# A change to a kernel

A Trainium2 kernel in raw Bass. Each change is traced through the code before it is run; then its result is given, and at the end why.

## The inputs

From the reference program:

~~~python
D_MODEL = 1024
BATCH = 1
SEQ = 512
DEPTH = 2
CHUNK = 64
MIX_WIDTH = D_MODEL
ATT_HEADS = 8
ATT_HEAD_DIM = 64
ATT_WIDTH = ATT_HEADS * ATT_HEAD_DIM
LEFT_CHUNKS = 8
BAND = (LEFT_CHUNKS + 1) * CHUNK
REL_CLIP = 256
RET_HEADS = 4
RET_HEAD_DIM = 128
RET_WIDTH = RET_HEADS * RET_HEAD_DIM
SPLIT_WIDTHS = (ATT_WIDTH, ATT_WIDTH, ATT_WIDTH, ATT_WIDTH,
                RET_WIDTH, RET_WIDTH, RET_WIDTH, RET_WIDTH)
IN_WIDTH = sum(SPLIT_WIDTHS)
EPS = 1e-6
ROPE_BASE = 10000.0
NEG_INF = -1e30
DEPTH_2 = 1
D_MIX = D_MODEL
N_MIXERS = 4
GROUP_W = D_MIX // N_MIXERS
HEAD_DIM = 64
N_HEADS_GROUP = GROUP_W // HEAD_DIM
QK_SCALE = HEAD_DIM ** -0.5
POOL_WINDOWS = (2, 4, 8, 16)
POOL_CH = GROUP_W // len(POOL_WINDOWS)
MAX_WINDOW = 16
RWKV_DECAY_LORA = 64
RWKV_A_LORA = 64
RWKV_GATE_LORA = 128
RWKV_COLS = 3 * GROUP_W + RWKV_DECAY_LORA + RWKV_A_LORA + RWKV_GATE_LORA
RWKV_GN_EPS = 64e-5
GLA_GATE_LORA = 16
GLA_GATE_TAU = 16.0
GLA_COLS = 4 * GROUP_W + GLA_GATE_LORA
def setup_inputs(seed=0):
    out = dict(first_inputs(seed))
    for name, value in second_inputs(seed + 1).items():
        if name != "x":
            out[name + "_2"] = value
    return out
def setup_inputs(seed=0):
    import zlib
    import numpy as np
    out = dict(_drawn_inputs(seed))
    spreads = {}
    factors = {'rel_bias': 6.771,
     'pool_b_2': 8.0,
     'rwkv_w2_2': 2.879,
     'rwkv_k_k_2': 15.825,
     'rwkv_ln_w_2': 2.683,
     'rwkv_ln_b_2': 29.314}
    for name, (base, spread) in spreads.items():
        noise = np.random.default_rng([zlib.crc32(name.encode()), seed]).standard_normal(out[name].shape)
        drawn = base * np.exp(spread * noise) if base else spread * noise
        out[name] = __import__('jax').numpy.asarray(drawn.astype(out[name].dtype))
    for name, factor in factors.items():
        out[name] = (out[name] * factor).astype(out[name].dtype)
    return out
~~~

## The kernel

This version passes the check below. Parts that the changes do not touch are left out, as marked.

~~~python
import itertools
import math
from contextlib import ExitStack
import concourse.bass as bass
import numpy as np
from concourse import mybir
F32 = mybir.dt.float32
F32R = mybir.dt.float32r
I32 = mybir.dt.int32
ALU = mybir.AluOpType
ACT = mybir.ActivationFunctionType
AX_X = mybir.AxisListType.X
P = 128
SEQ = 512
D = 1024
KT = D // P
# ... lines 17 to 26 left out
G = 256
# ... lines 28 to 38 left out
FFN_NORM, MIX_NORM, LAST_NORM = (2, 4), 3, 6
MID_NORM = FFN_NORM[0]
GAINS = ("gain0", "gain1", "final norm_ffn1", "norm_mix", "norm_ffn2", "final_gain", "norm_final")
NEXT_NORM = {0: 1, 1: MID_NORM, 2: MIX_NORM, 3: 4, 4: LAST_NORM}
BEFORE_NORM = {b: a for a, b in NEXT_NORM.items()}
TIME_BEFORE = {1: 0, 2: 1, MIX_NORM: 2, 4: MIX_NORM, LAST_NORM: 4}
# ... lines 45 to 63 left out
for _sem, _names in (
        ("rwkv operands by T", "sigma in,a gate in,gate out,key norm,key turned,bonus in,tokA turned,tokB turned"),
        ("rwkv operands by S", "rwkv tanh,rwkv sigmoid,sigma,a gate,g tok,key squares,key spread,rwkv exps,rwkv fades,bonus,tokA,tokB,"
# ... lines 67 to 76 left out
        self.sems, self.count, self.at, self.bank = {}, {}, {}, {}
# ... lines 78 to 86 left out
    def of(self, name, *key):
        if self.known is None:
            return self.sem(name), 1
        name, value = self.known[(name, *key)]
        return self.sem(name), value
# ... lines 92 to 104 left out
    def wait_ge(self, sem, value):
        if value > self.seen.get(sem.name, 0):
            self.seen[sem.name] = value
            self.e.wait_ge(sem, value)
def unit_order(t):
    order = []
    for n in range(2):
        product = lambda g: [t["w_tok"][n, g, u] for u in range(4)]
        order += [t["w_rot"][n, f] for f in range(8)] + product(0) + product(1) + product(2)
        order += [t["w_qk"][n, f] for f in QK_ORDER] + [t["w_ag"][n, f] for f in range(4)]
        order += [t["w_out"][n, g, half, pair] for g, half, pair in OUT_STEPS]
# ... lines 116 to 123 left out
    order += feed_forward(0)
    order += mixer_tiles(0, 1)
    order += mixer_tiles(10, 12, 11, 13) + mixer_group(0)
    order += [t["w_mix_ga"]] + mixer_tiles(14, 16, 15, 17)
    values, projections = mixer_group(1), mixer_tiles(*range(2, 10))
    order += values[0:3] + [projections[0], values[3]] + projections[1:]
    order += [t["w_mix_out"][f] for f in range(KT)] + [t["w_mix_out_rwkv"][u] for u in range(2)]
    return order + feed_forward(1)
class Region:
    def __init__(self, nc, names, at, end):
        self.nc, self.names, self.at, self.end = nc, names, -(-at // 32) * 32, end
    def room(self, name, *shape, dt=F32):
        self.names[name] = self.names.get(name, 0) + 1
        size = -(-int(np.prod(shape)) * 4 // 32) * 32
        assert self.at + size <= self.end, (name, self.at + size, self.end)
        h = self.nc.alloc_sbuf_tensor_at(f"sb_{name}_{self.names[name]}", [P, *shape], dt, offset=self.at)
        self.at += size
        return h[(slice(None),) * (1 + len(shape))]
class Memory:
    def __init__(self, nc, ctx):
        names = {}
        region = lambda at, end: Region(nc, names, at, end)
        stay = region(nc.sbuf_base, nc.sbuf_usable_end // 32 * 32)
        end = stay.end
        self.x = stay.room("x", KT, SEQ)
        self.raw = stay.room("raw", RAW, UNIT)
        self.w_high = stay.room("w_high", SPLIT, UNIT, dt=F32R)
        self.w_low = stay.room("w_low", SPLIT, UNIT, dt=F32R)
        self.cols = stay.room("cols", N_COLS)
        self.shared = stay.room("shared", N_SHARED)
        self.ident = self.shared
        self.ones = stay.room("ones", P)
        self.square = stay.room("square", 2, SEQ)
        self.square_sum = stay.room("square_sum", SEQ)
        self.inv_rms = stay.room("inv_rms", SEQ)
        self.inv_rms_t = stay.room("inv_rms_t", TT)
        self.small = stay.room("small", 256)
        self.mid_gain, self.mid_weight = stay.room("mid_gain", KT), stay.room("mid_weight", KT)
        self.mid_roots = stay.room("mid_roots", 3, TT)
# ... lines 163 to 168 stand in the diff
        phase_at = xg.at
        self.banks = [ctx.enter_context(nc.psum_tensor(f"bank{i}", [P, 512], F32)) for i in range(BANKS)]
# ... lines 171 to 176 stand in the diff
        y_at = r.at
# ... lines 178 to 183 stand in the diff
        m.att = r.room("att", 4, 1280)
        m.decays = r.room("decays", RET_HEADS, SEQ)
        rot_at = r.at
        m.rot = r.room("rot", 4, SEQ)
        m.strips = region(rot_at, end).room("strips", 4, SEQ)
        r = region(att_at, rot_at)
        m.prob, m.probT = r.room("prob", 4, SEQ), r.room("probT", 4, SEQ)
        m.raw_y = r.room("raw_y", 4, SEQ)
        m.inverse = r.room("inverse", SEQ)
        if first:
            r = region(att_at, rot_at)
            m.angle, m.turns, m.pos_f = (r.room(name, SEQ) for name in ("angle", "turns", "pos_f"))
            m.positions = r.room("positions", SEQ, dt=I32)
        over = region(y_at, att_at)
        m.ret_high, m.ret_low, m.att_high, m.att_low = (
            over.room(part, 4, SEQ, dt=F32R) for part in ("ret_high", "ret_low", "att_high", "att_low"))
        m.y = lambda k: ((m.att_high[:, k, :], m.att_low[:, k, :]) if k < 4 else
# ... lines 201 to 207 left out
    def mixers(self, region, rotary_at, xg_at, phase_at, end):
        m = self.mix = Stage()
        r = region(phase_at, end)
# ... lines 211 to 218 left out
        first_at = r.at
# ... lines 220 to 229 left out
        m.near = r.room("near", 4, TT * P)
        m.far = r.room("far", 4, 768)
        m.pad = 16
        r = region(near_at, end)
        m.p_in, m.s2, m.s4 = (r.room(n, 2, SEQ + m.pad) for n in ("p_in", "s2", "s4"))
        m.s8, m.s16 = (r.room(n, SEQ + m.pad) for n in ("s8", "s16"))
        m.window = r.room("window", 2, SEQ)
        m.inv_count = region(rotary_at, xg_at).room("inv_count", 2, SEQ)
        r = region(first_at, second_at)
        m.mixed = r.room("mixed", 8, SEQ)
        m.shifted = r.room("shifted", 2, SEQ)
        r = region(xg_at, phase_at)
        m.kkE, m.rE, m.bI, m.kI = (r.room(n, 2, SEQ) for n in ("kkE", "rE", "bI", "kI"))
        tok_at = r.at
        m.tokA, m.tokB = r.room("tokA", TT, 512), r.room("tokB", TT, 512)
        r = region(tok_at, phase_at)
        m.sigma, m.cum, m.a_gate, m.tmp = (r.room(n, 2, SEQ) for n in ("sigma", "cum", "a_gate", "tmp"))
# ... lines 247 to 252 stand in the diff
        y_at = r.at
        m.Pm, m.A_ak = (r.room(n, k, TT * P)[:, :, 0:TT * CHUNK] for n, k in (("Pm", 4), ("A_ak", 2)))
        m.Gv = r.room("Gv", 4, TT * 64)
        r = region(factors_at, kept_at)
        m.X, m.XT, m.AT = (r.room(n, 4, TT * P)[:, :, 0:TT * CHUNK] for n in ("X", "XT", "AT"))
        at_AT = r.at - 4 * 4 * TT * P
        m.CT = r.room("CT", 2, TT * P)[:, :, 0:TT * CHUNK]
        m.W1 = region(at_AT, kept_at).room("W1", TT, G)
        r = region(y_at, kept_at)
        m.y_high = r.room("y_high", KT, SEQ, dt=F32R)
        m.offset = r.room("offset", TT, G)
        m.y_low = r.room("y_low", KT, SEQ, dt=F32R)
        free_k = flat(m.kI)
        m.S, m.S1, *m.fades = (tiles(free_k[:, n * 256:(n + 1) * 256]) for n in range(4))
        m.U = flat(m.kkE).rearrange("p (a b) -> p a b", b=G)
    def columns(self, name):
        at, n = COLS[name]
        return self.cols[:, at:at + n]
    def col(self, name, i, rows=slice(0, P)):
        if name == GAINS[MID_NORM]:
            return self.mid_gain[:, i:i + 1]
        at = COLS[name][0] + i
        return self.cols[rows, at:at + 1]
    def table(self, name):
        at, n = MIXER[name]
# ... lines 278 to 303 left out
def halves(ap, m, right, dims="p (n c) -> p n c"):
    v = ap.rearrange(dims, c=2 * m) if "t" not in dims else ap.rearrange(dims, t=TT, c=2 * m)
    at = slice(m, 2 * m) if right else slice(0, m)
    return v[:, :, at] if len(v.shape) == 3 else v[:, :, :, at]
def by_halves(whole, left, right, size):
    n = 2 * SEQ // (2 * size)
    both = bass.AP(left.tensor, left.offset, [list(left.ap[0]), [2 * size, n], [right.offset + size - left.offset, 2],
                                              [1, size]])
    return whole.rearrange("p (n s c) -> p n s c", s=2, c=size), both
def head_tile(h):
    return slice(64 * (h % 2), 64 * (h % 2) + 64), h // 2
def near_slot(h):
    return 2 * (h % 2) + h // 2
def blk(i):
    return slice(i * P, (i + 1) * P)
def heads(ap):
    return ap.rearrange("p (h d) -> p h d", d=64)
# ... lines 321 to 326 stand in the diff
    p, of, bank = Engine(e, s), s.of, s.bank
    banks, x = mem.banks, mem.x
    emptied, held, turn, used = [None] * BANKS, set(), [0], [0]
    def take(key, freed_by):
        i = turn[0] % BANKS
        while i in held:
            turn[0] += 1
            i = turn[0] % BANKS
        turn[0] += 1
        if emptied[i]:
            p.wait_ge(*of(*emptied[i]))
        bank[key], emptied[i] = i, freed_by
        return i
    def group(out, pairs, *signal):
        for n, (lhsT, rhs) in enumerate(pairs):
            made = e.matmul(out, lhsT, rhs, start=n == 0, stop=n == len(pairs) - 1)
        if signal:
# ... lines 344 to 358 left out
    def feature_major(key, freed_by, n_units, k_tiles, rhs, made):
        i, k = take(key, freed_by), 0
        held.add(i)
# ... lines 362 to 372 left out
    def feature_steps(key, freed_by, k_tiles, rhs, made):
        i = take(key, freed_by)
        held.add(i)
# ... lines 376 to 409 left out
    def rms_norm(n):
        rms_sums(n)
        rms_spread(n)
    def rms_sums(n):
        p.wait_ge(*of(squares_by(n), n, KT - 1))
        i = take(("rms", n), ("rms root", n))
        for t in range(TT):
            e.matmul(banks[i][:, t:t + 1], mem.square_sum[:, blk(t)], mem.ones[:, 0:1], start=True,
# ... lines 418 to 426 left out
    def last_norm():
        n = LAST_NORM
        i = take(("rms", n), None)
        sums = ((("squares pooled", n, KT - 2), mem.square_sum), (("square", n, KT - 1), mem.square[:, (KT - 1) % 2, :]))
        for k, (made, squares) in enumerate(sums):
            p.wait_ge(*of(*made))
            for t in range(TT):
                last = e.matmul(banks[i][:, t:t + 1], squares[:, blk(t)], mem.ones[:, 0:1], start=k == 0 and t == 0,
# ... lines 435 to 439 left out
    def mid_sums():
        n = MID_NORM
        p.wait_ge(*of("squares pooled", n, KT - 1))
        p.wait_ge(*of("squares weighed", KT - 1))
        i = take(("rms", n), ("mid scaled",))
        for k, sums in enumerate((mem.square_sum, mem.weighed_sum)):
# ... lines 446 to 449 left out
    def mid_spread():
# ... lines 451 to 453 left out
        i = take(("rms spread", MID_NORM), ("rms ready", MID_NORM))
        p.wait_ge(*of("rms side", MID_NORM))
        spread(i, mem.inv_rms_t, "rms spread", MID_NORM)
# ... lines 457 to 461 left out
    def layer(n):
# ... lines 463 to 528 left out
        def values(j, q):
            if q == 0:
                y_bank[0] = take(("values", n, j), ("att out", n, j))
                held.add(y_bank[0])
# ... lines 533 to 542 left out
        def turn_inverses(j):
# ... lines 544 to 548 left out
            else:
                held.add(i)
# ... lines 551 to 578 left out
            for f in two:
                for key in range(4):
                    c = blk((f % 2) * 4 + key)
                    p.wait_ge(*(of("ret low", n, TT - 1) if half else of("att low", n, key)))
                    last = three_passes(banks[out[f]][:, :], (high[:, c], low[:, c]), m.y(4 * half + key),
                                        half == 1 and key == 0, half == 0 and key == 3)
                if f % 2:
                    last.then_inc(*p.up("weights used", i_unit))
                    if not half:
                        p.mark("out", n, f)
                elif not half:
                    last.then_inc(*p.up("out", n, f))
            if not half:
                held.difference_update(out[f] for f in two)
    def feed_forward(w):
        m, n = mem.ffn[w], FFN_NORM[w]
        p.mark("TensorE at", "ffn", w)
# ... lines 596 to 607 stand in the diff
                       lambda k: ("h low", w, k))
    def keep_busy(n):
        i = take(("unread", turn[0]), None)
        for _ in range(n):
            e.matmul(banks[i][:, :], mem.ones, mem.inv_rms, start=True, stop=True)
    def mixers():
        m, n = mem.mix, MIX_NORM
        p.mark("TensorE at", "mixers")
        def projected(name, f, *freed_by):
            feature_major((name, f), freed_by, 1, KT, xg, xg_low(n))
        projected("pool in", 0, "pool in landed", 0)
        projected("pool in", 1, "pool in landed", 1)
        rms_norm(n)
        def pool_outputs():
            for f in range(2):
                for r in (slice(0, 64), slice(64, 128)):
                    i = take(("pool out", f, r.start), ("y pool", f, r.start))
                    p.wait_ge(*of("pooled"))
# ... lines 626 to 722 left out
        def operand_steps():
            yield
            for f in range(2):
                for what, r in (("sigma", slice(0, 64)), ("a gate", slice(64, 128))):
                    i = take((what, f), (what, f))
                    p.wait_ge(*of("rwkv tanh"))
                    group(banks[i][:, :], [(m.lora[r, 0, blk(f)], m.mixed[r, 6, :])], what + " in", f)
            i = take(("key norm",), ("key floored",))
            p.wait_ge(*of("key squares"))
# ... lines 732 to 750 left out
        def fill_gla(n):
# ... lines 752 to 754 left out
            elif n < 6:
# ... lines 756 to 758 left out
                if n == 5:
                    p.mark("xg read", MIX_NORM)
# ... lines 761 to 769 left out
    def inverse(m):
        before_products = ("rE",)
        def gram(what, two, left, right):
            out = [take((what, h), {"AT": ("XT made", 2, h), "X": ("X made", 2, h)}.get(what, (what, h))) for h in two]
            p.wait_ge(*of(*before_products))
            for t in range(TT):
                for c in (0, 1):
                    for h, i in zip(two, out):
# ... lines 778 to 781 left out
                        if t == TT - 1 and c:
                            made.then_inc(*p.up(what + " product", h))
# ... lines 784 to 802 left out
        held.add(bonus)
# ... lines 804 to 874 left out
    def recurrence(m):
# ... lines 876 to 882 left out
        def output_parts():
            for f in range(KT):
                i = take(("mix out", f), ("mix added", f))
                held.add(i)
# ... lines 887 to 899 left out
        for c in range(n_chunks):
# ... lines 901 to 908 left out
            if c % 2 == 0:
                o = take(("rwkv out", t), ("rwkv out landed", t))
                held.add(o)
# ... lines 912 to 945 left out
        for f in range(KT):
            if f % 4 == 0:
                n, high, low = next_unit()
            i = take(("mix last", f), ("out added", MIX_NORM, f))
# ... lines 950 to 971 left out
def vector_engine(e, s, mem, units):
    v, of, x = Engine(e, s), s.of, mem.x
# ... lines 974 to 976 left out
    def tt(out, a, b, op, *signal):
        v.wait_ge(*v.before())
        e.tensor_tensor(out, a, b, op).then_inc(*v.up(*signal))
# ... lines 980 to 982 left out
    def stt(out, a, scalar, b, op0, op1, *signal):
        v.wait_ge(*v.before())
        e.scalar_tensor_tensor(out=out, in0=a, scalar=scalar, in1=b, op0=op0, op1=op1).then_inc(*v.up(*signal))
# ... lines 986 to 988 left out
    def reduce(out, in_, *signal):
        v.wait_ge(*v.before())
        e.tensor_reduce(out, in_, AX_X, ALU.add).then_inc(*v.up(*signal))
    def scan(out, data, *signal):
        v.wait_ge(*v.before())
        e.tensor_tensor_scan(out, mem.table("restart"), data, 0.0, ALU.mult, ALU.add).then_inc(*v.up(*signal))
# ... lines 995 to 1004 left out
    def split_through(end):
        while done[0] < min(end, len(units)):
# ... lines 1007 to 1012 left out
    def use(n=1):
        for _ in range(n):
            split_through(used[0] + SPLIT)
            used[0] += 1
    def xg_low(norm, f):
        v.wait_ge(*of("xg high", norm, f))
        stt(mem.xg_low[:, f, :], x[:, f, :], mem.col(GAINS[norm], f), mem.xg_high[:, f, :].bitcast(F32),
            ALU.mult, ALU.subtract, "xg low", norm, f)
    def sum_squares(norm):
        split_through(used[0] + SPLIT)
        for f in range(1, KT):
            v.wait_ge(*of("square", norm, f))
            tt(mem.square_sum, mem.square_sum, mem.square[:, f % 2, :], ALU.add, "squares added", norm, f)
    def rms_norm(n):
        v.mark("VectorE at norm", n)
        v.wait_ge(*of("rms root", n))
        recip(mem.inv_rms_t, mem.inv_rms_t, "rms side", n)
    def weigh(f):
        v.wait_ge(*of("square", LAST_NORM, f))
        ts(x[:, f, :], x[:, f, :], mem.col(GAINS[LAST_NORM], f), None, ALU.mult, ALU.bypass, *STEP)
    def last_norm():
        n = LAST_NORM
        weigh(KT - 1)
        v.wait_ge(*of("rms root", n))
        recip(mem.inv_rms_t, mem.inv_rms_t, "rms side", n)
        v.wait_ge(*of("rms spread", n))
        for a, b in OUT_PIECES:
            tt(x[:, a:b, :], x[:, a:b, :], over_tiles(bank("rms spread", n)[:, :], b - a), ALU.mult, "normed", a)
    def mid_columns():
        tt(mem.mid_gain, mem.columns("final_gain"), mem.columns("norm_ffn1"), ALU.mult, "mid gain")
        tt(mem.mid_weight, mem.columns("final_gain"), mem.columns("final_gain"), ALU.mult, *STEP)
# ... lines 1044 to 1050 stand in the diff
               "squares weighed", 0)
    def mid_norm():
        n, (inv_mid, squares, inv_ffn) = MID_NORM, (mem.mid_roots[:, k, :] for k in range(3))
        v.mark("VectorE at norm", n)
        v.wait_ge(*of("mid root"))
        recip(inv_mid, inv_mid, *STEP)
        tt(squares, inv_mid, inv_mid, ALU.mult, *STEP)
        tt(squares, bank("rms", n)[:, TT:2 * TT], squares, ALU.mult, "mid scaled")
        v.wait_ge(*of("rms root", n))
        recip(inv_ffn, inv_ffn, *STEP)
        tt(mem.inv_rms_t, inv_mid, inv_ffn, ALU.mult, "rms side", n)
    def layers_normed(f):
        v.wait_ge(*of("mid ready"))
        stt(x[:, f, :], x[:, f, :], mem.col("final_gain", f), mem.inv_mid, ALU.mult, ALU.mult, *STEP)
    def rounded_low(low, value, high, *key):
        v.wait_ge(*of("y high", *key))
        tt(low, value, high.bitcast(F32), ALU.subtract, "y low", *key)
    def added(n, f, factor):
        v.wait_ge(*of("out", n, f))
        stt(x[:, f, :], bank("out", n, f)[:, :], factor, x[:, f, :], ALU.mult, ALU.add, "out added", n, f)
    def output_product(n, n_units, factor):
        for f in range(KT):
            use(n_units)
            added(n, f, factor)
            if NEXT_NORM[n] != LAST_NORM:
                xg_low(NEXT_NORM[n], f)
            elif f:
                weigh(f - 1)
    def rotary_tables():
# ... lines 1080 to 1087 left out
        ts(m.turns, m.angle, 1.0 / TWO_PI, ROUND, ALU.mult, ALU.add, *STEP)
        ts(m.turns, m.turns, ROUND, None, ALU.subtract, ALU.bypass, *STEP)
        for part in (part1, part2, part3):
            stt(m.angle, m.turns, -part, m.angle, ALU.mult, ALU.add, *STEP)
        ts(m.angle, m.angle, math.pi * (1 - 1e-7), -math.pi * (1 - 1e-7), ALU.min, ALU.max, "angle")
    def layer(n):
# ... lines 1094 to 1096 left out
        rms_norm(n)
# ... lines 1098 to 1100 left out
        def rotate(name, pair):
# ... lines 1102 to 1109 left out
            tt(out[:, 2 * pair + 1, :], t1, t2, ALU.add, "rotated", n, name, pair)
# ... lines 1111 to 1150 left out
        def queries(f):
            out = m.qT[:, f, :] if f < 4 else m.kT[:, f - 4, :]
            v.wait_ge(*of("qk", n, f))
            stt(out, bank("qk", n, f)[:, :], -ATT_DIM ** -0.5 if f < 4 else 1.0, mem.inv_rms, ALU.mult, ALU.mult,
# ... lines 1155 to 1175 left out
        def scores(j, q):
# ... lines 1177 to 1179 left out
            for k in range(2):
# ... lines 1181 to 1187 left out
                e.tensor_tensor_reduce(
                    out=m.prob[:, buf, 0:keys], in0=bank("scores", n, h, q)[:, 0:keys],
                    in1=m.strips[:, h % 4, 512 - keys:512], scale=1.0, scalar=3e38, op0=ALU.add, op1=ALU.min,
# ... lines 1191 to 1216 left out
        def att_low(j):
            v.wait_ge(*of("att high", n, j))
            tt(m.att_low[:, j, :], m.raw_y[:, j, :], m.att_high[:, j, :].bitcast(F32), ALU.subtract, "att low", n, j)
        use()
        att_gated(0)
        att_gated(1)
        att_gated(2)
        values(3)
        att_gated(3)
        for j in range(4):
            att_low(j)
        last = len(OUT_STEPS) - 1
        for step, (g, half, pair) in enumerate(OUT_STEPS):
            if 0 < step < last:
                use()
            if not half:
                for f in (4 * g + 2 * pair, 4 * g + 2 * pair + 1):
# ... lines 1234 to 1251 stand in the diff
            v.wait_ge(*of("rms ready", n))
            tt(m.gate[:, b, :], bank("gate", w, f)[:, :], mem.inv_rms, ALU.mult, "gate scaled", w, f)
            v.wait_ge(*of("up", w, f))
            tt(m.up[:, b, :], bank("up", w, f)[:, :], mem.inv_rms, ALU.mult, "up scaled", w, f)
            v.wait_ge(*of("silu", w, f))
            tt(m.up[:, b, :], m.gate[:, b, :], m.up[:, b, :], ALU.mult, "gated", w, f)
            v.wait_ge(*of("h high", w, f))
            tt(m.h_low[:, f, :], m.up[:, b, :], m.h_high[:, f, :].bitcast(F32), ALU.subtract, "h low", w, f)
        output_product(n, 3, 0.5)
    def mixers():
        m, n, small = mem.mix, MIX_NORM, mem.small
        fence("mixers")
        use(2)
        rms_norm(n)
        memset(m.p_in[:, :, 0:m.pad], 0.0, *STEP)
        tt(small[:, 168:170], mem.columns("pool_b"), mem.columns("pool_scale"), ALU.mult, "pool shift")
        v.wait_ge(*of("rms ready", n))
# ... lines 1269 to 1271 left out
        def linear_attention(name, fill, mix):
# ... lines 1273 to 1278 left out
            def logs(n):
# ... lines 1280 to 1282 left out
                if size > 64:
# ... lines 1284 to 1286 left out
                    tt(right, right, last.to_broadcast([P, 2 * nb, size // 2]), ALU.add, *STEP)
# ... lines 1288 to 1331 left out
            def finish():
                squares = groups_of(flat(k2 if name == "hgrn" else mem.square), G)
                v.wait_ge(*of("mixed landed", name, 1))
                tt(squares, y, y, ALU.mult, *STEP)
# ... lines 1336 to 1339 left out
                reduce(ms, split(squares), "mean square", name)
# ... lines 1341 to 1357 left out
        ts(keep_lb, lb, -1.0, 1.0, ALU.mult, ALU.add, *STEP)
        q2, k2, c2, _ = m.operands["hgrn"]
        low = m.E2[0]
        for f in range(2):
# ... lines 1362 to 1369 left out
            ts(c2[:, f, :], c2[:, f, :], keep_lb[:, f:f + 1], lb[:, f:f + 1], ALU.mult, ALU.add, *STEP)
            ts(k2[:, f, :], c2[:, f, :], -1.0, 1.0, ALU.mult, ALU.add, *STEP)
# ... lines 1372 to 1375 left out
        tt(c2, c2, low, ALU.add, *STEP)
        def gla_steps():
# ... lines 1378 to 1382 left out
            for f in range(2):
                v.wait_ge(*of("gla gate", f))
                ts(c2[:, f, :], bank("gla gate", f)[:, :], mem.col("gla_b", f), 0.0, ALU.add, ALU.min, "gla low", f)
            for f in range(2):
                use()
                v.wait_ge(*of("gla q", f))
                stt(q2[:, f, :], bank("gla q", f)[:, :], 0.125, mem.inv_rms, ALU.mult, ALU.mult, "gla q landed", f)
# ... lines 1390 to 1406 left out
        ts(small[:, 100:108], mu, -1.0, 1.0, ALU.mult, ALU.add, "kept")
        def rwkv_steps():
            for f in range(8):
# ... lines 1410 to 1417 left out
                stt(m.mixed[:, f, 1:], shifted[:, 0:SEQ - 1], mem.col("rwkv_mu", f), m.mixed[:, f, 1:],
                    ALU.mult, ALU.add, "rwkv mixed", f)
                yield
        rr, rk, kk, eI = m.mixed[:, 0:2, :], m.mixed[:, 2:4, :], m.bI, m.rE
        def operand_steps():
# ... lines 1423 to 1431 left out
            for f in range(2):
                v.wait_ge(*of("key turned", f))
                stt(kk[:, f, :], rk[:, f, :], mem.col("rwkv_k_k", f), bank("key turned", f)[:, :], ALU.mult, ALU.mult,
# ... lines 1435 to 1440 left out
            stt(m.bI, m.bI, -1.0, eI, ALU.mult, ALU.mult, *STEP)
            yield
            for f in range(2):
                ts(m.tmp[:, f, :], m.a_gate[:, f, :], 1.0, mem.col("rwkv_k_a", f), ALU.subtract, ALU.mult, *STEP)
                stt(rk[:, f, :], m.tmp[:, f, :], 1.0, rk[:, f, :], ALU.add, ALU.mult, *STEP)
                stt(m.sigma[:, f, :], rr[:, f, :], mem.col("rwkv_r_k", f), rk[:, f, :], ALU.mult, ALU.mult, *STEP)
# ... lines 1447 to 1472 left out
    def inverse(m, finish_gla):
        fence("inverse")
        def masked(what, out, h, mask):
            v.wait_ge(*of(what + " product", h))
            tt(chunks(out), chunks(bank(what, h)[:, 0:TT * CHUNK]), over_tiles(mask), ALU.mult, what, h)
        def first_pairs(what, ap, h, mask, *signal):
            v.wait_ge(*of(what + " product", h))
            v.wait_ge(*v.before())
            e.copy_predicated(chunks(ap), over_tiles(mask).bitcast(I32),
                              chunks(bank(what, h)[:, 0:TT * CHUNK])).then_inc(*v.up(*signal))
# ... lines 1483 to 1505 left out
        for size in (2, 4, 8, 16, 32):
            def update(what, ap, right, h):
                part = halves(ap, size, right)
                v.wait_ge(*of(what + " step", size, h))
                tt(part, part, bank(what + " step", size, h)[:, 0:128].rearrange("p (n c) -> p n c", c=size),
                   ALU.add, what + " made", 2 * size, h)
# ... lines 1512 to 1525 left out
    def recurrence(m):
# ... lines 1527 to 1533 left out
        for k, (name, f) in enumerate((name, f) for name in ("hgrn", "gla") for f in range(2)):
            v.wait_ge(*of("y high", name, f))
            stt(m.y_low[:, 2 + k, :], bank("turned y", name, f)[:, :], mem.col(name + "_norm", f), m.y_high[:, 2 + k, :],
                ALU.mult, ALU.subtract, "y low", name, f)
        def add_output(f):
            v.wait_ge(*of("mix out", f))
            tt(x[:, f, :], x[:, f, :], bank("mix out", f)[:, :], ALU.add, "mix added", f)
# ... lines 1541 to 1549 left out
        def finish_tile(t):
            out, squares = out_r[:, t, :], m.U[:, t, :]
# ... lines 1552 to 1557 left out
            tt(squares, out, out, ALU.mult, *STEP)
            reduce(var, heads(squares), "rwkv var", t)
# ... lines 1560 to 1565 left out
            tt(out, out, m.offset[:, t, :], ALU.add, "rwkv gated", t)
# ... lines 1567 to 1572 left out
        for c in range(n_chunks):
            t, r = c // 2, slice(64 * (c % 2), 64 * (c % 2) + 64)
            if c:
                v.wait_ge(*of("carried", c))
                tt(m.U[r, t, :], bank("carried", c)[r, 0:G], m.W1[r, t, :], ALU.add, "U", c)
            next(filler)
            if c < n_chunks - 1:
                v.wait_ge(*of("S step", c))
                tt(m.S1, tiles(bank("S step", c)[:, 0:G]), m.S, ALU.add, *STEP)
# ... lines 1582 to 1596 left out
            pass
        next(finishing[TT - 1])
        for f in range(KT):
            if f % 4 == 0:
                use()
            v.wait_ge(*of("mix last", f))
            tt(x[:, f, :], x[:, f, :], bank("mix last", f)[:, :], ALU.add, "out added", MIX_NORM, f)
            if f:
                xg_low(NEXT_NORM[MIX_NORM], f - 1)
        xg_low(NEXT_NORM[MIX_NORM], KT - 1)
    memset(mem.ones[:, :], 1.0, "ones")
    v.wait_ge(s.loads("columns"), 16)
    split_through(1)
    for f in range(KT):
        xg_low(0, f)
    sum_squares(0)
    mid_columns()
# ... lines 1614 to 1621 stand in the diff
    last_norm()
def scalar_engine(e, s, mem, units, t):
    a, of, x = Engine(e, s), s.of, mem.x
    done, used = [0], [0]
    def bank(*key):
        return mem.banks[s.bank[key]]
    def act(out, in_, *signal, func=ACT.Identity, scale=1.0, bias=0.0, accum=None):
        if a.last:
            a.wait_ge(*a.before())
        e.activation(out, in_, func, bias=bias, scale=scale, accum_out=accum).then_inc(*a.up(*signal))
    STEP = ("ScalarE step",)
    def fence(*key):
        a.mark("ScalarE at", *key)
        for name in ("TensorE at", "VectorE at", "GpSimdE at"):
            if s.known and (name, *key) in s.known:
                a.wait_ge(*of(name, *key))
    def split_through(end):
        while done[0] < min(end, len(units)):
# ... lines 1640 to 1646 left out
    def use(n=1):
        for _ in range(n):
            split_through(used[0] + SPLIT)
            used[0] += 1
    def x_made(norm, f):
        if norm == 0:
            a.wait_ge(s.loads(f"x load {f}"), 16)
        else:
            a.wait_ge(*of("out added", BEFORE_NORM[norm], f))
    def xg_high(norm, f):
        x_made(norm, f)
        if norm:
            a.wait_ge(*of("xg read", norm - 1))
        if norm == MID_NORM:
            a.wait_ge(*of("mid gain"))
        act(mem.xg_high[:, f, :], x[:, f, :], "xg high", norm, f, scale=mem.col(GAINS[norm], f))
    def square(norm, f):
        before = TIME_BEFORE.get(norm)
        x_made(norm, f)
        if before is not None:
            if f == 0:
                a.wait_ge(*of("rms", before))
            elif f == 1:
# ... lines 1670 to 1680 stand in the diff
            square(norm, f)
    def rms_norm(n):
        a.wait_ge(*of("rms", n))
        a.wait_ge(*of("VectorE at norm", n))
        act(mem.inv_rms_t, bank("rms", n)[:, 0:TT], "rms root", n, func=ACT.Sqrt, scale=1.0 / D, bias=EPS)
        a.wait_ge(*of("rms spread", n))
        act(mem.inv_rms, bank("rms spread", n)[:, :], "rms ready", n)
    def mid_norm():
        n, (inv_mid, squares, inv_ffn) = MID_NORM, (mem.mid_roots[:, k, :] for k in range(3))
        a.wait_ge(*of("rms", n))
        a.wait_ge(*of("VectorE at norm", n))
        act(inv_mid, bank("rms", n)[:, 0:TT], "mid root", func=ACT.Sqrt, scale=1.0 / D, bias=EPS)
        a.wait_ge(*of("mid scaled"))
        act(inv_ffn, squares, "rms root", n, func=ACT.Sqrt, scale=1.0 / D, bias=EPS)
        a.wait_ge(*of("rms spread", n))
        act(mem.inv_rms, bank("rms spread", n)[:, :], "rms ready", n)
        a.wait_ge(*of("mid spread"))
        act(mem.inv_mid, bank("mid spread")[:, :], "mid ready")
    def added(n, f):
        if NEXT_NORM[n] != LAST_NORM:
            xg_high(NEXT_NORM[n], f)
        square(NEXT_NORM[n], f)
# ... lines 1703 to 1706 left out
    def output_product(n, n_units):
        if NEXT_NORM[n] == LAST_NORM:
# ... lines 1709 to 1718 left out
    def layer(n):
# ... lines 1720 to 1722 left out
        rms_norm(n)
# ... lines 1724 to 1741 left out
        def ret_values(h):
# ... lines 1743 to 1746 left out
            for q in range(TT):
                act(mem.square[:, 1, blk(q)], values[:, blk(q)], *STEP, func=ACT.Square, accum=ss[:, q:q + 1])
# ... lines 1749 to 1820 left out
        for j in range(4):
            a.wait_ge(*of("ag scaled", n, j))
            act(m.feat["ag"][:, j, :], m.feat["ag"][:, j, :], "ag bent", n, j, func=ACT.Silu)
        inverse_rows(3)
        for j in range(4):
            a.wait_ge(*of("att gated", n, j))
            act(m.att_high[:, j, :], m.raw_y[:, j, :], "att high", n, j)
        last = len(OUT_STEPS) - 1
        for step, (g, half, pair) in enumerate(OUT_STEPS):
            if 0 < step < last:
                use()
            if not half:
                for f in (4 * g + 2 * pair, 4 * g + 2 * pair + 1):
                    xg_high(NEXT_NORM[n], f)
                    if f == KT - 1:
                        use()
                    square(NEXT_NORM[n], f)
# ... lines 1838 to 1848 stand in the diff
            act(m.h_high[:, f, :], m.up[:, b, :], "h high", w, f)
        output_product(n, 3)
    def mixers():
        m, n, small = mem.mix, MIX_NORM, mem.small
        fence("mixers")
        use(2)
        rms_norm(n)
        def linear_attention(name, fill):
            q2, k2, c2, v2 = m.operands[name]
            def factor(n):
                size, x2 = ORDER[n], m.E2[n % 2]
                cr = halves(flat(c2), size, True)
                el, er = (halves(flat(x2), size, side) for side in (False, True))
                scale = 1.0 if name == "hgrn" else 1.0 / 16
                a.wait_ge(*of("log factor", name, n))
                if size < 64:
                    act(flat(x2), flat(x2), "exp factor", name, n, func=ACT.Exp, scale=scale)
# ... lines 1866 to 1895 left out
            def finish():
                width = G if name == "hgrn" else 64
                ms = small[:, 128:128 + TT * G // width]
                a.wait_ge(*of("mean square", name))
# ... lines 1900 to 1970 left out
        def operand_steps():
            a.wait_ge(*of("rwkv mixed", 7))
            act(m.mixed[0:64, 6, :], m.mixed[0:64, 6, :], "rwkv tanh", func=ACT.Tanh)
            a.wait_ge(*of("xg read", MIX_NORM))
            for f in range(2):
                act(m.kI[:, f, :], m.mixed[:, 2 + f, :], "key squares", func=ACT.Square, scale=mem.col("rwkv_k_k", f))
            yield
            for f in range(2):
                for what, out, bias in (("sigma", m.sigma, "rwkv_w0"), ("a gate", m.a_gate, "rwkv_a0")):
                    a.wait_ge(*of(what + " in", f))
                    act(out[:, f, :], bank(what, f)[:, :], what, f, func=ACT.Sigmoid, bias=mem.col(bias, f))
# ... lines 1982 to 2060 left out
    def recurrence(m):
# ... lines 2062 to 2108 left out
        for f in range(KT):
            if f % 4 == 0:
                use()
            xg_high(NEXT_NORM[MIX_NORM], f)
            square(NEXT_NORM[MIX_NORM], f)
# ... lines 2114 to 2128 left out
    for f, end in OUT_PIECES[1::2]:
        a.wait_ge(*of("normed", f))
        e.dma_start(t["outT"][:, f:end, :], x[:, f:end, :]).then_inc(s.loads("out stored"), 16)
def gpsimd_engine(e, s, mem, t):
    g, of = Engine(e, s), s.of
    STEP = ("GpSimdE step",)
    def tt(out, a, b, op, *signal):
        if g.last:
            g.wait_ge(*g.before())
        e.tensor_tensor(out, a, b, op).then_inc(*g.up(*signal))
    def fence(*key):
        g.mark("GpSimdE at", *key)
        for name in ("TensorE at", "VectorE at", "ScalarE at"):
            if s.known and (name, *key) in s.known:
                g.wait_ge(*of(name, *key))
    def pool_squares(norm):
        for f in range(1, KT - (norm == LAST_NORM)):
# ... lines 2146 to 2152 stand in the diff
        g.wait_ge(*of("rms ready", n))
        if n == 0:
            g.wait_ge(*of("rotary"))
        e.dma_start(m.decays, t["decays"]).then_inc(s.loads("decays"), 16)
        def load_strip(h):
            slot = s.loads(f"strip {h % 4}")
            e.dma_start(m.strips[:, h % 4, :], t["strips"][n, h]).then_inc(slot, 16)
            g.wait_ge(slot, 16 * (2 * n + h // 4 + 1))
            e.memset(m.strips[0:64, h % 4, 448:512], NEG_INF).then_inc(*g.up("strip", n, h))
        g.wait_ge(*of("rotated", n, "rk", 1))
        for h in range(4):
            load_strip(h)
        gate = m.tok["rg"]
        for i in range(TT):
            g.wait_ge(*of(landed("rg", i), n, i))
            g.wait_ge(*of("ret normed", n, RET_HEADS - 1))
            tt(gate[:, i, :], gate[:, i, :], m.tok["rv"][:, i, :], ALU.mult, "ret gated", n, i)
# ... lines 2170 to 2178 stand in the diff
        fence("mixers")
        for out, name in ((m.mixer, "mixer"), (m.rows, "rows"), (m.lora, "lora"), (m.gla_w2[0:16, :], "gla_w2"),
                          (m.pool_w, "pool_w")):
            e.dma_start(out, t[name]).then_inc(s.loads("mixer tables"), 16)
        e.dma_start(m.inv_count, t["inv_count"]).then_inc(s.loads("inv count"), 16)
        w, pad = SEQ + m.pad, m.pad
        g.wait_ge(*of("pool in landed", 1))
        tt(m.s2[:, :, 1:w], m.p_in[:, :, 1:w], m.p_in[:, :, 0:w - 1], ALU.add, *STEP)
        tt(m.s4[:, :, 3:w], m.s2[:, :, 3:w], m.s2[:, :, 1:w - 2], ALU.add, *STEP)
        tt(m.s8[:, 7:w], m.s4[:, 1, 7:w], m.s4[:, 1, 3:w - 4], ALU.add, *STEP)
        tt(m.s16[:, 15:w], m.s8[:, 15:w], m.s8[:, 7:w - 8], ALU.add, *STEP)
        g.wait_ge(s.loads("inv count"), 16)
        for rows64, f, sums in ((slice(0, 64), 0, m.s2[:, 0]), (slice(64, 128), 0, m.s4[:, 0]),
                                (slice(0, 64), 1, m.s8), (slice(64, 128), 1, m.s16)):
            tt(m.window[rows64, f, :], sums[rows64, pad:], m.inv_count[rows64, f, :], ALU.mult, *STEP)
        tt(m.window, m.window, m.p_in[:, :, pad:], ALU.subtract, "pooled")
        norms, root = mem.small[:, 176:192], mem.small[:, 192:208]
# ... lines 2196 to 2200 left out
    def inverse(m):
# ... lines 2202 to 2208 left out
        for size in (2, 4, 8, 16, 32):
            for h in HEADS:
                g.wait_ge(*of("Pm product", size, h))
                if h < 2:
                    g.wait_ge(*of("AT", h + 2))
                    below(size, h + 2)
                elif size < 32:
                    below(2 * size, h - 2)
        bonus = mem.small[:, 112:128]
        g.wait_ge(*of("y made", "gla"))
        g.wait_ge(*of("tokB", TT - 1))
        g.wait_ge(*of("bonus"))
        for i in range(TT):
            tt(heads(m.offset[:, i, :]), heads(m.tokB[:, i, G:]),
               bonus[:, 4 * i:4 * i + 4].unsqueeze(2).to_broadcast([P, 4, 64]), ALU.mult, *STEP)
        tt(m.offset, m.offset, over_tiles(m.rows[:, 1, :]), ALU.add, *STEP)
        tt(m.offset, m.offset, m.g_tok, ALU.mult, *STEP)
# ... lines 2226 to 2232 stand in the diff
    layer(1)
    feed_forward(0)
    mixers()
    feed_forward(1)
def sync_engine(e, s, mem, units, t):
    q, of, x = Engine(e, s), s.of, mem.x
    def load_unit(n):
        if n >= RAW:
            q.wait_ge(*of("weights split", n - RAW))
        e.dma_start(mem.raw[:, n % RAW, 0:units[n].shape[-1]], units[n]).then_inc(s.loads(f"weights {n % RAW}"), 16)
    load_unit(0)
    e.dma_start(mem.cols, t["cols"]).then_inc(s.loads("columns"), 16)
    q.wait_ge(s.loads("x load 1"), 16)
    load_unit(1)
    q.wait_ge(s.loads(f"x load {KT // 2}"), 16)
    for n in range(2, len(units)):
        load_unit(n)
    for f, end in OUT_PIECES[0::2]:
        q.wait_ge(*of("normed", f))
        e.dma_start(t["outT"][:, f:end, :], x[:, f:end, :]).then_inc(s.loads("out stored"), 16)
# ... lines 2253 to 2259 left out
        mem, units = Memory(nc, ctx), unit_order(t)
# ... lines 2261 to 2281 left out
        at, n = MIXER[name]
# ... lines 2283 to 2361 left out
~~~

## The check

Each version is built for the chip and then run in the instruction-level simulator with its race detector on. The run must end, and the outputs must be finite and agree with the reference within bounds. A version can fail by a data race, a semaphore race, a deadlock, NaN or inf, wrong values, a read of memory that it has not written, or a refusal by the build. The simulator fills memory that was never written with NaN and refuses most reads of bytes that still belong to an earlier tile. The race detector takes semaphore waits and drains, with what follows from them, as order. Queue order serves between TensorE's matmuls and transposes, except in the row-tile case below; on another engine it does not order a compute instruction's write after an earlier compute instruction's read, whatever the distance. It also counts as data races, when nothing orders them, two engines on one PSUM bank and 32-partition quadrant, reads included; two matmuls from different row tiles of one tiling mode into one bank and quadrant; and two Pool instructions in which different Q7 cores both read or both write the same 16 partitions, the cores being counted from each operand's start partition. A wait on an engine's compute instruction covers its earlier compute instructions. Most reads of SBUF or PSUM bytes last written under another tensor's name are refused, padding included.

## Change 1, to the kernel above

~~~diff
--- before.py
+++ after.py
@@ -163,6 +163,7 @@
         rotary_at = stay.at
         self.cos, self.sin = stay.room("cos", SEQ), stay.room("sin", SEQ)
         self.weighed_sum, self.inv_mid = self.cos, self.sin
+        self.squares = {}
         xg_at = stay.at
         xg = region(xg_at, end)
         self.xg_high, self.xg_low = xg.room("xg_high", KT, SEQ, dt=F32R), xg.room("xg_low", KT, SEQ, dt=F32R)
@@ -171,6 +172,10 @@
         self.layers = [self.layer(region, phase_at, end, n == 0) for n in range(LAYERS)]
         self.ffn = [self.feed_forward(region(phase_at, end)) for _ in range(2)]
         self.mixers(region, rotary_at, xg_at, phase_at, end)
+        for norm, at in ((FFN_NORM[0], self.gates_at), (FFN_NORM[1], self.scores_at)):
+            self.squares[norm] = region(at, end).room("squares", KT, SEQ)
+    def square_of(self, norm, f):
+        return self.squares[norm][:, f, :] if norm in self.squares else self.square[:, f % 2, :]
     def layer(self, region, phase_at, end, first):
         m = Stage()
         r = region(phase_at, end)
@@ -178,6 +183,7 @@
         m.feat = {"rq": r.room("rq", 4, SEQ), "rk": r.room("rk", 4, SEQ)}
         m.qT = r.room("qT", 4, SEQ)
         m.kT = r.room("kT", 4, SEQ)
+        self.gates_at = r.at
         m.feat["ag"] = r.room("ag", 4, SEQ)
         m.tok = {name: r.room(name, TT, 512) for name in ("av", "rv", "rg")}
         att_at = r.at
@@ -247,6 +253,7 @@
         m.eB = region(rotary_at, xg_at).room("eB", 2, SEQ)
         kept_at = end - 4 * TT * G
         m.g_tok = region(kept_at, end).room("g_tok", TT, G)
+        self.scores_at = first_at
         r = region(first_at, kept_at)
         m.M_rk, m.M_rb = (r.room(n, 4, TT * P)[:, :, 0:TT * CHUNK] for n in ("M_rk", "M_rb"))
         m.W2T = r.room("W2T", TT, 2, P)
@@ -321,6 +328,10 @@
 def landed(name, t):
     by_vector = name not in ("rg", "v") and (name != "av" or t % 2)
     return name + (" landed by V" if by_vector else " landed by S")
+def units_ahead(w):
+    return 4 if FFN_NORM[w] == MID_NORM else 3
+def units_at(w, f):
+    return min(f, 2) if units_ahead(w) == 3 else min(f, 1 if f < 3 else 2)
 def squares_by(norm):
     return "squares added" if norm == 0 else "squares pooled"
 def tensor_engine(e, s, mem, units):
@@ -596,12 +607,13 @@
         order = [(what, f) for f in range(FT) for what in ("gate", "up")]
         def project(what, f):
             feature_major((what, w, f), (what + " scaled", w, f), 1, KT, xg, xg_low(n))
-        for what, f in order[:3]:
+        ahead = units_ahead(w)
+        for what, f in order[:ahead]:
             project(what, f)
         (mid_sums() if n == MID_NORM else rms_sums(n))
-        project(*order[3])
+        project(*order[ahead])
         (mid_spread() if n == MID_NORM else rms_spread(n))
-        for what, f in order[4:]:
+        for what, f in order[ahead + 1:]:
             project(what, f)
         p.mark("xg read", n)
         output_product(n, 3, FT, lambda k: (m.h_high[:, k, :], m.h_low[:, k, :]),
@@ -1044,7 +1056,7 @@
     def weigh_square(f):
         v.wait_ge(*of("square", MID_NORM, f))
         if f:
-            stt(mem.weighed_sum, mem.square[:, f % 2, :], mem.mid_weight[:, f:f + 1], mem.weighed_sum, ALU.mult,
+            stt(mem.weighed_sum, mem.square_of(MID_NORM, f), mem.mid_weight[:, f:f + 1], mem.weighed_sum, ALU.mult,
                 ALU.add, "squares weighed", f)
         else:
             ts(mem.weighed_sum, mem.square_sum, mem.mid_weight[:, 0:1], None, ALU.mult, ALU.bypass,
@@ -1234,18 +1246,27 @@
                     added(n, f, 1.0)
                     if f:
                         xg_low(NEXT_NORM[n], f - 1)
-                    if NEXT_NORM[n] == MID_NORM and f >= 2:
-                        weigh_square(f - 2)
+                    if NEXT_NORM[n] == MID_NORM and f == 2:
+                        weigh_square(0)
         xg_low(NEXT_NORM[n], KT - 1)
         use()
     def feed_forward(w):
         m, n = mem.ffn[w], FFN_NORM[w]
         fence("ffn", w)
-        use(3)
-        (mid_norm() if n == MID_NORM else rms_norm(n))
+        use()
+        if n == MID_NORM:
+            for f in range(1, KT):
+                weigh_square(f)
+                if f in (3, 5):
+                    use()
+            use()
+            mid_norm()
+        else:
+            use(2)
+            rms_norm(n)
         for f in range(FT):
             b = f % 2
-            use(min(f, 2))
+            use(units_at(w, f))
             if n == MID_NORM and 1 <= f <= KT:
                 layers_normed(f - 1)
             v.wait_ge(*of("gate", w, f))
@@ -1614,8 +1635,6 @@
     v.wait_ge(s.loads("shared tables"), 32)
     layer(0)
     layer(1)
-    for f in (KT - 2, KT - 1):
-        weigh_square(f)
     feed_forward(0)
     mixers()
     feed_forward(1)
@@ -1670,11 +1689,9 @@
                 a.wait_ge(*of(squares_by(before), before, KT - 1))
             if f == 2 or before == MID_NORM:
                 a.wait_ge(*of("rms spread", before))
-        if f > 2:
+        if f > 2 and norm not in mem.squares:
             a.wait_ge(*of(squares_by(norm), norm, f - 2))
-            if norm == MID_NORM:
-                a.wait_ge(*of("squares weighed", f - 2))
-        act(mem.square[:, f % 2, :] if f else mem.square_sum, x[:, f, :], "square", norm, f, func=ACT.Square)
+        act(mem.square_of(norm, f) if f else mem.square_sum, x[:, f, :], "square", norm, f, func=ACT.Square)
     def sum_squares(norm):
         split_through(used[0] + SPLIT)
         for f in range(KT):
@@ -1838,11 +1855,11 @@
     def feed_forward(w):
         m, n = mem.ffn[w], FFN_NORM[w]
         fence("ffn", w)
-        use(3)
+        use(units_ahead(w))
         (mid_norm() if n == MID_NORM else rms_norm(n))
         for f in range(FT):
             b = f % 2
-            use(min(f, 2))
+            use(units_at(w, f))
             a.wait_ge(*of("gate scaled", w, f))
             act(m.gate[:, b, :], m.gate[:, b, :], "silu", w, f, func=ACT.Silu)
             a.wait_ge(*of("gated", w, f))
@@ -2146,7 +2163,7 @@
             g.wait_ge(*of("square", norm, f))
             if norm == MID_NORM and f == 1:
                 g.wait_ge(*of("squares weighed", 0))
-            tt(mem.square_sum, mem.square_sum, mem.square[:, f % 2, :], ALU.add, "squares pooled", norm, f)
+            tt(mem.square_sum, mem.square_sum, mem.square_of(norm, f), ALU.add, "squares pooled", norm, f)
     def layer(n):
         m = mem.layers[n]
         fence("layer", n)
@@ -2170,9 +2187,11 @@
         for h in range(4, 8):
             g.wait_ge(*of("biased", n, h - 4, TT - 1))
             load_strip(h)
-        pool_squares(NEXT_NORM[n])
+        if NEXT_NORM[n] != MID_NORM:
+            pool_squares(NEXT_NORM[n])
     def feed_forward(w):
         fence("ffn", w)
+        pool_squares(FFN_NORM[w])
         pool_squares(NEXT_NORM[FFN_NORM[w]])
     def mixers():
         m = mem.mix
@@ -2226,7 +2245,6 @@
         tt(m.g_tok, m.g_tok, over_tiles(m.rows[:, 0, :]), ALU.mult, "gate ready")
     def recurrence(m):
         fence("recurrence")
-        pool_squares(NEXT_NORM[MIX_NORM])
     e.dma_start(mem.shared, t["shared"]).then_inc(s.loads("shared tables"), 16)
     e.dma_start(mem.layers[0].positions, t["positions"]).then_inc(s.loads("shared tables"), 16)
     layer(0)
~~~

### Trace

**Step 1, the hunks.**
- Memory: an empty `squares` dict, then two [P, KT, SEQ] rooms: norm 2 at `gates_at`, norm 4 at `scores_at`. `square_of` picks them or falls back to the two `mem.square` slots.
- `layer`: `gates_at` is recorded before `ag`.
- `mixers`: `scores_at = first_at`.
- `units_ahead`, `units_at`: counts of weight units.
- TensorE feed-forward: four projections instead of three precede `mid_sums`.
- VectorE `weigh_square`: reads `square_of`.
- VectorE layer: only `weigh_square(0)` remains, at f == 2. Feed-forward: weighing 1..7, with `use()` interleaved.
- VectorE top level: the tail weighing is removed.
- ScalarE `square`: the reuse waits go for norms 2 and 4, and the write goes to `square_of`.
- ScalarE feed-forward: `use` counts.
- GpSimdE: pooling reads `square_of`; pooling of norms 2 and 4 moves from `layer` and `recurrence` into `feed_forward`, after the fence.

**Step 2, norm 2 addresses.** `y_at = r.at` follows `r = region(phase_at, end)`, so it is offset 0 of the phase. `rq`, `rk`, `qT` and `kT` are 4·512·4 = 8192 bytes each, so `gates_at` is at 32768. `squares` takes 8·512·4 = 16384 bytes, 32768 to 49152: exactly `ag` (8192) and `av` (4·512·4 = 8192). Are the output operands hit? `over = region(y_at, att_at)` places `ret_high`, `ret_low`, `att_high` and `att_low` at 0, 8192, 16384 and 24576, ending at 32768. The operands still being multiplied touch the new buffer's edge and do not enter it. `prob`, `raw_y` and `strips` start at `att_at` or later.

**Step 3, is `ag`/`av` dead at the first write?** ScalarE writes slot f = 1 in the OUT_STEPS loop. Before it, for j = 0..3: `a.wait_ge(*of("att gated", n, j))`. Gating by `ag` consumes the value product, whose bank is taken with `("att out", n, j)`; that product reads `av` on TensorE. The bodies of `att_gated` and `values` are left out, but the printed names put both reads before "att gated". ScalarE's own "ag bent" work is covered by `a.wait_ge(*a.before())` in `act`. GpSimdE reads only `rg` and `rv` of the token tiles. No overlap in time is visible.

**Step 4, norm 4 addresses.** `r = region(first_at, kept_at)` puts `M_rk` and `M_rb` first, each 4·4·128·4 = 8192 bytes. The 16384 bytes of `squares` cover just these two; `W2T` and the later `y_at` lie above, so `y_high` and `y_low`, read until the last "mix last", are untouched. When is slot 1 written? `x_made` waits "out added", MIX_NORM, 1, which VectorE signals after waiting "mix last" 1. TensorE issues that after its whole chunk loop, and a wait on an engine's compute instruction covers its earlier compute instructions. So `M_rk` and `M_rb` have had their last reads, and VectorE's masked writes of them are older still. `mixed`, also starting at `first_at`, belongs to earlier stages.

**Step 5, removed reuse waits.** Without "squares pooled" f−2, f = 1, 2, 3 … 7 each write their own slot once; f = 0 goes to `square_sum`. No slot is reused, so nothing needs that wait. Slot 0 is never written; is it read? `pool_squares` starts at f = 1, and `weigh_square(0)` takes `mem.square_sum`. So no NaN enters.

**Step 6, `square_sum`.** VectorE reads it in `weigh_square(0)`. GpSimdE's first add, f = 1, waits `("squares weighed", 0)` as before. Norm 3's f = 0 write waits "rms" of norm 2, made after TensorE's read in `mid_sums`. Norm 6's waits "rms" of norm 4.

**Step 7, do feed-forward writes overrun unread squares?** The fence now precedes the pool and weigh reads, so it no longer protects them. Feed-forward's layout is left out, so assume any overlap. VectorE's first write is "gate scaled", after "rms ready". That comes from ScalarE after "rms" and "rms spread"; TensorE's `mid_sums` waits "squares pooled" KT−1 and "squares weighed" KT−1, and `rms_sums` waits `squares_by(n)`. Hence all GpSimdE reads precede. VectorE's own weighing reads precede too, by that same chain. ScalarE's `silu` and `h high` come later again.

**Step 8, the shared `mem.square`.** Norm 3 writes slots 1 and 0 at f = 1, 2. The previous pooled user is norm 1, finished before ScalarE's waits in norm 2; f = 1 also waits norm 2's pooling. GLA's `finish` writes it on VectorE after norm 3's rms; norm 6 writes it after "out added" of feed-forward 1. No gap.

**Step 9, unit counts.** For w = 0 the old cumulative `use` was 3, 4, 6, 8 at f = 0..3. The new is 4, 4+1 = 5, 5+1 = 6, 8. VectorE before the loop: 1, plus f = 3 and f = 5, plus 1 = 4; ScalarE `use(4)`. For w = 1: VectorE 1+2 = 3, ScalarE 3, `min(f, 2)` as before. Totals agree: 4+1+1+2(FT−3) = 2FT.

**Step 10, can the waits form a cycle?** Let u0 be the first unit. A `use` at count u splits below u + SPLIT, with the freed slot that of u−1 (the body is left out). The fourth waits at most for u0+2, and TensorE reaches it without needing weighing, since projections 0..3 precede `mid_sums`. Projection order[4], unit u0+4, comes before `mid_spread`; four uses split below u0+3+SPLIT. Previously order[3] needed u0+3 with below u0+2+SPLIT, the same margin. At f = 1 the use concerns u0+3, at f = 2 u0+4: both are projected before VectorE gets past `mid_norm`'s results or need nothing from it.

Banks: g0, u0, g1, u1, rms, g2 and two spreads are eight takes; up2 is the first to reuse, waiting on "gate scaled" 0, which follows "rms ready". No circle.

**Step 11, fence and pooling.** GpSimdE enters `fence("ffn", 0)`, waiting on marks of the other engines. In layer 1 VectorE waits only "square" 0, and ScalarE's norm 2 waits concern norm 1, pooled in `layer(0)`. Nobody waits on norm 2's pooling before its own feed-forward mark. For norm 4, ScalarE waits norm 3's pooling, done in `feed_forward(0)`. Pooling order stays 1, 2, 3, 4, 6, and weighing 0..7, so the counters rise in order. `mark` itself is left out.

**Step 12, legality.** The new operands are fp32 SBUF tiles from partition 0, for VectorE and GpSimdE; no PSUM reaches GpSimdE. The sums keep their values and order.

**Step 13, weighing.** No fault was followed to an end. The riskiest new access is ScalarE's norm 2 square into the `ag`/`av` bytes, closed by `a.wait_ge(*of("att gated", n, j))`; next is norm 4's into `M_rk`/`M_rb`, closed by "out added". The remaining doubt sits in omitted bodies. The forecast is that this version passes.

Verdict before the run: it passes the check (chance of passing: 88 in 100).

### Result

The version passed the check. It also gave the right result on a Trainium2 chip.

## Why change 1 passed

A near version deadlocked:

~~~text
DeadlockException: Deadlock detected!
simulate(): machine quiescent with 5 timeline(s) still parked — deadlock:
  Core 0: DVE waits for ACT, ACT waits for PE, PE waits for DVE.
  Core 0: DVE is stuck at I-10497 (EventSemaphore, just before kernel.py:991): weights_high (Sem193) is 113 and must be >= 114. ACT I-13776 (Activation, kernel.py:1650) would add 1, but comes 1 instruction after I-13775, where ACT is stuck; 139 more instructions would add to it.
[cut]
~~~

From that version to this one:

~~~diff
--- before.py
+++ after.py
@@ -332,5 +332,5 @@
     return 4 if FFN_NORM[w] == MID_NORM else 3
 def units_at(w, f):
-    return min(f, 2) if units_ahead(w) == 3 else min(f, 1 + f // 3)
+    return min(f, 2) if units_ahead(w) == 3 else min(f, 1 if f < 3 else 2)
 def squares_by(norm):
     return "squares added" if norm == 0 else "squares pooled"
~~~

The riskiest part is the pacing of weight splits in the first feed-forward. The code decides it: TensorE consumes two units per `f` (`gate` and `up`), so VectorE and ScalarE may claim only two more per trip once the early claims are absorbed.

The kept line, `min(f, 1 if f < 3 else 2)`, gives 0, 1, 1, 2, 2 and so on. With four units ahead, the running totals are 4, 5, 6, 8, 10, 12, 14, or 2(f+1) from f = 2. If, as the trace infers, a use at count u needs the slot of unit u−1, the last claim at `f`, from f = 2 on, needs only gate `f`, which does not depend on anything VectorE does later in that trip.

The near version's `1 + f // 3` agrees through f = 5, then gives 3 at f = 6, 7, 8 and 4 at f = 9. Its totals are 15, 18, 21, 25 against 14, 16, 18, 20. The splits soon ask for slots of units TensorE cannot yet reach, since its banks are freed by `gate scaled` and `up scaled` from VectorE. That is the printed cycle: DVE needs `weights_high` 114, ACT is stuck one instruction before supplying it, ACT waits for PE, PE for DVE. The exact semaphores on the last two legs, and the trip, are likely only; the message does not name them.

The relocated squares were race-free in the passing run.

The trace in hindsight. Step 9 decided it: its totals, 4+1+1+2(FT−3) = 2FT, are what the near version breaks from f = 6. Step 10 then tested the waits only at f = 1 and f = 2, so the later trips rest on step 9's constant two per trip. Step 3 relied on the omitted `att_gated` and `values`, step 10 on the omitted split bodies and bank count, and step 11 on the omitted `mark`. The passing run settles those doubts for this version in the simulator, and the separate chip run gave the right result.

To carry over. When a change shifts how many weight units are claimed ahead of a projection loop, compare the running claims with the running consumption on every trip, well past the first few, since a schedule that agrees early can drift into a wait cycle.
